# A change to a kernel

A Trainium2 kernel in raw Bass. Each change is traced through the code before it is run; then its result is given, and at the end why.

## The inputs

From the reference program:

~~~python
D_MODEL = 1024
BATCH = 1
SEQ = 2048
DEPTH = 1
MIX_WIDTH = D_MODEL
RET_HEADS = 8
RET_WIDTH = MIX_WIDTH // 2
RET_V_DIM = RET_WIDTH // RET_HEADS
RET_QK_DIM = RET_V_DIM // 2
RET_CHUNK = 128
RET_ROT_BASE = 10000.0
ATT_HEADS = 8
ATT_WIDTH = MIX_WIDTH - RET_WIDTH
ATT_HEAD_DIM = ATT_WIDTH // ATT_HEADS
DILATED_PATTERNS = ((128, 1), (512, 4), (2048, 16))
ATT_BLOCK = 128
ROPE_THETA = 500000.0
ROPE_DIM = ATT_HEAD_DIM // 4
D_FF = -(-8 * D_MODEL // (3 * 256)) * 256
RMS_EPS = 1e-6
GN_EPS = 1e-5
PROJ_SPLITS = (RET_HEADS * RET_QK_DIM, RET_HEADS * RET_QK_DIM, RET_WIDTH, RET_WIDTH,
               ATT_WIDTH, ATT_WIDTH, ATT_WIDTH)
PROJ_WIDTH = sum(PROJ_SPLITS)
kernel_name = 'hybrid_retention_dilated_attn_block'
_drawn_inputs = setup_inputs
def setup_inputs(seed: int = 0) -> dict:
    key = jax.random.key(seed)
    ks = jax.random.split(key, 12)
    def gain(k):
        return 1.0 + 0.05 * jax.random.normal(k, (DEPTH, D_MODEL), jnp.float32)
    x = jax.random.normal(ks[0], (BATCH, SEQ, D_MODEL), jnp.float32)
    offsets = jax.random.randint(ks[1], (BATCH, 1), 0, 4096, dtype=jnp.int32)
    positions = (jnp.arange(SEQ, dtype=jnp.int32)[None, :] + offsets).astype(jnp.int32)
    w_in = jax.random.normal(ks[2], (DEPTH, D_MODEL, PROJ_WIDTH), jnp.float32) * D_MODEL ** -0.5
    w_out = jax.random.normal(ks[3], (DEPTH, MIX_WIDTH, D_MODEL), jnp.float32) * MIX_WIDTH ** -0.5
    w_gate = jax.random.normal(ks[4], (DEPTH, D_MODEL, D_FF), jnp.float32) * D_MODEL ** -0.5
    w_up = jax.random.normal(ks[5], (DEPTH, D_MODEL, D_FF), jnp.float32) * D_MODEL ** -0.5
    w_down = jax.random.normal(ks[6], (DEPTH, D_FF, D_MODEL), jnp.float32) * D_FF ** -0.5
    return {'x': x, 'positions': positions, 'w_in': w_in, 'w_out': w_out,
            'g_pre_mix': gain(ks[7]), 'g_post_mix': gain(ks[8]),
            'g_pre_ffn': gain(ks[9]), 'g_post_ffn': gain(ks[10]),
            'w_gate': w_gate, 'w_up': w_up, 'w_down': w_down}
def setup_inputs(seed=0):
    import zlib
    import numpy as np
    out = dict(_drawn_inputs(seed))
    spreads = {}
    factors = {}
    for name, (base, spread) in spreads.items():
        noise = np.random.default_rng([zlib.crc32(name.encode()), seed]).standard_normal(out[name].shape)
        drawn = base * np.exp(spread * noise) if base else spread * noise
        out[name] = __import__('jax').numpy.asarray(drawn.astype(out[name].dtype))
    for name, factor in factors.items():
        out[name] = (out[name] * factor).astype(out[name].dtype)
    return out
~~~

## The kernel

This version passes the check below. Parts that the changes do not touch are left out, as marked.

~~~python
import math
from contextlib import ExitStack
import concourse.bass as bass
from concourse import mybir
F32 = mybir.dt.float32
F32R = mybir.dt.float32r
I32 = mybir.dt.int32
ACT = mybir.ActivationFunctionType
ALU = mybir.AluOpType
AX = mybir.AxisListType
P = 128
SEQ = 2048
DM = 1024
KT = DM // P
CHUNKS = SEQ // P
# ... lines 16 to 18 left out
ATT_HEADS, ATT_D = 8, 64
# ... lines 20 to 30 left out
AO_W = 2 * ATT_D + 4
# ... lines 32 to 35 left out
    def sb(self, name, shape, dt=F32, side="left"):
        return self.ctx.enter_context(self.nc.sbuf_tensor(f"{self.phase}_{name}", shape, dt, side=side))
    def ps(self, name, shape, dt=F32):
# ... lines 39 to 55 left out
FRAME = 8192
FRAMES = 1664
AREA = FRAMES + 17 * FRAME
def near_buffers(nc, s, q, k):
    def place(name, at):
        return nc.alloc_sbuf_tensor_at(f"{name}_{s}", [P, SEQ], F32R, offset=at)
# ... lines 62 to 81 left out
def project(nc, D, first):
# ... lines 83 to 87 left out
    with ExitStack() as ctx:
        m = Mem(nc, ctx, "pr")
        def place(name, shape, at, dt=F32):
            return nc.alloc_sbuf_tensor_at(name, shape, dt, offset=at)
# ... lines 92 to 103 left out
        w_hi, w_lo, w_raw = ([place(f"pr_{name}{s}", [P, KT, P], AREA + (9 + 2 * s + at) * 4096, dt) for s in range(2)]
# ... lines 105 to 110 left out
        later = [FRAMES + n * FRAME for n in range(6)]
# ... lines 112 to 124 left out
        v_w_loaded = m.sems("v_w_loaded", KT)
# ... lines 126 to 144 left out
        with nc.Block() as block:
            @block.sync
            def _(sp):
# ... lines 148 to 173 left out
                sp.wait_ge(v_split, KT)
# ... lines 175 to 249 left out
            def _(dve):
                def split_tile(pos, s):
                    t = 2 * pos + s
                    dve.wait_ge(w_loaded[s], 16 * pos + 16)
                    nc.vector.tensor_copy(w_hi[s][:], w_raw[s][:]).then_inc(hi_split, 1)
                    dve.wait_ge(hi_split, t + 1)
                    nc.vector.tensor_tensor(w_lo[s][:], w_raw[s][:], w_hi[s][:].bitcast(F32), ALU.subtract).then_inc(split, 1)
                def split_v_w(i, ks):
                    for k in ks:
                        dve.wait_ge(v_hi_split, KT * i + k + 1)
                        nc.vector.tensor_tensor(v_lo[i][:, k], v_raw[i][:, k], v_hi[i][:, k].bitcast(F32),
                                                ALU.subtract).then_inc(v_split, 1)
# ... lines 262 to 273 left out
                def low(c):
                    t = bass.ts(c, P)
                    dve.wait_ge(h_hi_done, c + 1)
                    nc.vector.tensor_tensor(hT_lo[:, :, t], tp[:, c % 2], hT_hi[:, :, t].bitcast(F32), ALU.subtract).then_inc(h_lo_done, 1)
# ... lines 278 to 322 left out
                def lows(pos, i):
                    a = 8 * (pos - ATT0) + i
                    dve.wait_ge(hi_done, a + 1)
                    nc.vector.tensor_tensor(lo[:, i % 2, :], rows[:, i % NR, :], hi[:, i % 2, :].bitcast(F32), ALU.subtract).then_inc(lo_done, 1)
# ... lines 327 to 358 left out
            def _(pe):
# ... lines 360 to 384 left out
                for c in range(CHUNKS):
# ... lines 386 to 393 left out
                    values(0, c, range(KT // 2, KT)).then_inc(group_done, 1)
                    if c == 0:
                        transposes(2)
                pe.wait_ge(v_split, 2 * KT)
                for c in range(CHUNKS):
# ... lines 399 to 402 left out
                    values(1, c, range(KT)).then_inc(group_done, 1)
# ... lines 404 to 490 left out
            def _(pool):
# ... lines 492 to 505 left out
                for n, (kind, c) in enumerate((("ret", 2), ("att", 0))):
# ... lines 507 to 511 left out
                    for half in range(2):
                        h = slice(half * SEQ // 2, (half + 1) * SEQ // 2)
                        for value in turns_parts():
                            then(nc.gpsimd.tensor_scalar(part[:], turns[:, h], value, None, ALU.mult))
                            then(nc.gpsimd.tensor_tensor(angle[:, h], angle[:, h], part[:], ALU.subtract))
# ... lines 517 to 536 left out
def attention_blocks():
    out = []
    for p, d in enumerate(PATTERNS):
# ... lines 540 to 543 left out
def attention(nc, D, bank, first, mixed):
    blocks = attention_blocks()
    NB = len(blocks)
    NU = ATT_HEADS // 2
    ALL = NU * NB
    SCALE = ATT_D ** -0.5
    NS, AHEAD, TURNED, KEPT = 3, 4, 3, 6
    QUAD = 4
    QUADS = ALL // QUAD
    RING = 16
    SUMS, LEAST = (0, 2 * ATT_D + 1), 2 * ATT_D + 2
    NEAR = CHUNKS
    m = Mem(nc, None, "at")
    ident, mask, vblk = (first[n] for n in ("ident", "mask", "vblk"))
    def place(name, shape, frame, offset=0, dt=F32):
        return nc.alloc_sbuf_tensor_at(f"at_{name}", shape, dt, offset=FRAMES + frame * FRAME + offset)
    q_by4 = place("q_by4", [P, 2, SEQ], 6, dt=F32R)
    k_by4 = place("k_by4", [P, 2, 2, SEQ], 8, dt=F32R)
    q_by16 = place("q_by16", [P, 2, SEQ], 12, dt=F32R)
    prob = place("prob", [P, 4, 2, 2 * P], 14)
    probT = place("probT", [P, KEPT, 2, 2, P], 22)
    oT = place("oT", [P, 2, QUAD * P], 15)
    orow = place("orow", [P, RING, AO_W], 15, 6144)
    s_ps = bank[:, 0:NS, :].rearrange("p n (h k) -> p n h k", h=2)
    t_ps = bank[:, NS:NS + TURNED, :].rearrange("p n (h b q) -> p n h b q", h=2, b=2)
    oT_ps = bank[:, NS + TURNED, :]
    o_ps = bank[:, 7, :].rearrange("p (n c) -> p n c", n=QUAD)
    consts, qk_first, qk_rest, v_loaded = (first[n] for n in ("consts", "qk_first", "qk_rest", "v_loaded"))
    permuted = m.sem("permuted")
    scored, maxed, exped = m.sem("scored"), m.sem("maxed"), m.sem("exped")
# ... lines 574 to 577 left out
    stored = m.sems("stored", RING)
# ... lines 579 to 588 left out
        _, t0, d, before = blocks[j]
# ... lines 590 to 596 left out
    def sync(sp):
        def store(u, j):
# ... lines 599 to 601 left out
            sp.dma_start(dst[:, bass.ds(u * AO_W, AO_W)], orow[:, j % RING, :]).then_inc(stored[j % RING], 16)
# ... lines 603 to 696 left out
    def vector(dve):
# ... lines 698 to 711 left out
        def copy_out(q):
            dve.wait_ge(turned_back, q + 1)
            at = QUAD * q % RING
            nc.vector.tensor_copy(orow[:, at:at + QUAD, 1:1 + 2 * ATT_D], o_ps[:]).then_inc(o_copied, 1)
        LIFT, OUT = 8, 11
        for n in range(ALL):
# ... lines 718 to 723 left out
            dve.wait_ge(stored[n % RING], 16 * (n // RING) + 16)
# ... lines 725 to 797 left out
    mixed["rows_stored"] = [(sem, 16 * (NU * NB // RING) + 16) for sem in stored]
    spent = [sem for sem in m.given if sem not in stored]
    return spent + [consts, qk_first, qk_rest] + v_loaded + first["row_free"]
WIDE = FRAMES + 22 * FRAME
# ... lines 802 to 805 left out
def mix(nc, D, ident, bank):
# ... lines 807 to 812 left out
    def place(name, shape, at, dt=F32):
        return nc.alloc_sbuf_tensor_at(f"mx_{name}", shape, dt, offset=at)
# ... lines 815 to 817 left out
    w_hi = place("w_hi", [P, KT, DM], frame(4), F32R)
    w_lo = place("w_lo", [P, KT, DM], frame(8), F32R)
    mT_hi = [place(f"mT_hi{i}", [P, KT, P], frame(13 - i), F32R) for i in range(2)]
    mT_lo = [place(f"mT_lo{i}", [P, KT, P], frame(13 - i, 4096), F32R) for i in range(2)]
# ... lines 822 to 838 left out
    weight = place("weight", [P, 3, 8], WIDE + 28160)
# ... lines 840 to 843 left out
    hT = place("hT", [P, KT, P], WIDE + 34816)
# ... lines 845 to 855 left out
    names = ("waited consts w_split w_hi_split zeroed turned k_done q_dec_ready "
             "scored prob_done output kv_done kv_masked state_done squared var_sum var_done "
             "rooted ret_done maxed differed exped dens_done sum_done recip_done weighted parted parts_a att_done "
             "mix_turned gated hi_a hi_b lo_a lo_b y0_done y_done y_sq y_mean y_root y_lifted x1_done half_set x_sq x_mean x_root "
             "h2_done h_turned h_copied").split()
    S = {n: m.sem(n) for n in names}
    qkv_loaded, att_loaded = m.sems("qkv_loaded", 2), m.sems("att_loaded", 2)
    x_loaded = m.sems("x_loaded", 2)
    x1_stored, h_stored = m.sem("x1_stored"), m.sem("h_stored")
    late_consts, gains_loaded, w_loaded = m.sem("late_consts"), m.sem("gains_loaded"), m.sem("w_loaded")
    CONSTS = 3
    bounds = {}
    LAG_MIX, LAG_OUT, LAG_H = 1, 2, 3
    FIRST, LAST = LAG_H + 1, CHUNKS - 2
    def steps(eng, step, then=None):
        for c in range(FIRST):
            step(c, c % 2, lambda lag, c=c: 0 <= c - lag < CHUNKS)
        with eng.Fori(0, (LAST - FIRST) // 2) as it:
            for s in range(2):
                step(2 * it + (FIRST + s), s, lambda lag: True)
        for c in range(LAST, CHUNKS + LAG_H - 1):
# ... lines 877 to 879 left out
    def later(d):
        return not isinstance(d, int) or d > 0
    def wait_loaded(eng, sem, c, s, each):
        if isinstance(c, int):
# ... lines 884 to 894 left out
    def turn_h(pe, d):
        pe.wait_ge(S["h2_done"], d + 1)
        pe.wait_ge(S["h_copied"], d)
        for i in range(KT):
            last = nc.tensor.transpose(tp[:, i, :], h2[:, i * P:(i + 1) * P], ident[:])
        last.then_inc(S["h_turned"], 1)
    def lift_y(dve, d, half):
        dve.wait_ge(S["y_sq"], 2 * d + 1 + half)
        if half == 0 and later(d):
# ... lines 904 to 906 left out
        nc.vector.tensor_tensor(x1[:, cols], y_ps[:, half, :], gain_mix[:, cols], ALU.mult).then_inc(S["y_lifted"], 1)
    def make_x1(dve, d, s):
# ... lines 909 to 912 left out
        dve.wait_ge(S["y_lifted"], 2 * d + 2)
        wait_loaded(dve, x_loaded[s], d, s, 1)
        nc.vector.scalar_tensor_tensor(x1[:], x1[:], ssq[:, 1:2], xin[:, s], ALU.mult, ALU.add).then_inc(S["x1_done"], 1)
    def make_h2(dve, d):
# ... lines 917 to 919 left out
        if later(d):
            dve.wait_ge(S["h_turned"], d)
        nc.vector.scalar_tensor_tensor(h2[:], x1[:], ssq[:, 3:4], gain_ffn[:], ALU.mult, ALU.mult).then_inc(S["h2_done"], 1)
    def square_y(act, d):
        act.wait_ge(S["y_done"], d + 1)
# ... lines 925 to 968 left out
    def early_vector(dve, j, permuted, all_permuted):
# ... lines 970 to 972 left out
        if j >= 24 and j % 2 == 0 and j < 42 and j != 32:
            k = (j - 24) // 2 - (j > 32)
            nc.vector.tensor_copy(w_hi[:, k, :], w_out[:, k, :]).then_inc(S["w_hi_split"], 1)
# ... lines 976 to 980 left out
    def early_gpsimd(pool):
        nc.gpsimd.memset(minus_half[:], -0.5).then_inc(S["half_set"], 1)
        for k in range(KT):
            pool.wait_ge(S["w_hi_split"], k + 1)
            nc.gpsimd.tensor_tensor(w_lo[:, k, :], w_out[:, k, :], w_hi[:, k, :].bitcast(F32),
                                    ALU.subtract).then_inc(S["w_split"], 1)
# ... lines 987 to 990 left out
    def sync(sp, fed):
# ... lines 992 to 1001 left out
        def step(c, s, on):
# ... lines 1003 to 1011 left out
            if on(LAG_OUT):
                sp.dma_start(xin[:, s], D["x"][bass.ts(c - LAG_OUT, P), :]).then_inc(x_loaded[s], 16)
# ... lines 1014 to 1022 left out
        steps(sp, step, lambda c: fed["load_early"](sp, c))
    def tensor(pe):
        def step(c, s, on):
            def turn_mix():
# ... lines 1027 to 1032 left out
                else:
                    pe.wait_ge(S["h_copied"], c - LAG_H)
# ... lines 1035 to 1039 left out
            def products():
                first = not later(c)
                for u in range(NU):
# ... lines 1043 to 1052 left out
                    nc.tensor.matmul(flat[:, at:at + HU * RET_DV], q_dec[:, u, :], state[:, s, u, :], start=u == 0, stop=False,
                                     skip_group_check=True)
                    for h in range(HU):
                        e = slice(at + h * RET_DV, at + (h + 1) * RET_DV)
                        last = nc.tensor.matmul(flat[:, e], probT[:, u, h, :], values(s)[:, e], start=False,
                                                stop=u == NU - 1 and h == HU - 1, skip_group_check=True)
# ... lines 1059 to 1062 left out
                for u in range(NU):
                    for h in range(HU):
                        v = values(s)[:, (u * HU + h) * RET_DV:(u * HU + h + 1) * RET_DV]
                        rows = slice(h * RET_DK, (h + 1) * RET_DK)
                        last = nc.tensor.matmul(kv_ps[rows, u, :], k_dec[:, u, rows], v, start=True, stop=True,
                                                tile_position=(0, h * RET_DK), skip_group_check=True)
                last.then_inc(S["kv_done"], 1)
            if on(0):
                wait_loaded(pe, qkv_loaded[s], c, s, 3)
                if later(c):
                    if on(LAG_H + 1):
                        pe.wait_ge(S["h_copied"], c - LAG_H)
                    elif on(LAG_MIX + 1):
# ... lines 1076 to 1081 left out
                if later(c):
                    pe.wait_ge(S["prob_done"], 2 * c)
                    pe.wait_ge(S["kv_masked"], c)
                for u in range(NU):
                    for h in range(HU):
                        at = slice(h * RET_DK, (h + 1) * RET_DK)
                        last = nc.tensor.matmul(s_ps[:, u, h], qkv[at, s, 2 + u, :], qkv[at, s, u, :], start=True, stop=True,
                                                tile_position=(h * RET_DK, 0), skip_group_check=True)
                last.then_inc(S["scored"], 1)
            if on(LAG_OUT):
                d = c - LAG_OUT
                if isinstance(c, int) and d == 0:
                    pe.wait_ge(S["w_split"], KT)
                pe.wait_ge(S["lo_b"], d + 1)
                if later(d):
                    pe.wait_ge(S["y_lifted"], 2 * d - 1)
                out_half(0, s).then_inc(S["y0_done"], 1)
            if isinstance(c, int) and c == LAG_MIX:
                products()
                turn_mix()
            else:
                if on(LAG_MIX):
                    turn_mix()
                if on(0):
                    products()
            if on(LAG_H):
                d = c - LAG_H
                pe.wait_ge(S["h2_done"], d + 1)
                if on(LAG_MIX):
                    pe.wait_ge(S["gated"], c)
                    pe.wait_ge(S["lo_a"], c)
                else:
                    pe.wait_ge(S["h_copied"], d)
                for i in range(KT):
                    last = nc.tensor.transpose(tp[:, i, :], h2[:, i * P:(i + 1) * P], ident[:])
                last.then_inc(S["h_turned"], 1)
            if on(LAG_OUT):
                d = c - LAG_OUT
                if later(d):
                    pe.wait_ge(S["y_lifted"], 2 * d)
                out_half(1, s).then_inc(S["y_done"], 1)
        def out_half(half, s):
            n = 0
            for k in range(KT):
                for a, w in ((mT_hi, w_hi), (mT_hi, w_lo), (mT_lo, w_hi)):
                    last = nc.tensor.matmul(y_ps[:, half, :], a[s][:, k, :], w[:, k, half * GROUP:(half + 1) * GROUP],
                                            start=n == 0, stop=n == 3 * KT - 1)
                    n += 1
            return last
        steps(pe, step)
    def vector(dve, fed):
        dve.wait_ge(S["consts"], 16 * CONSTS)
        def step(c, s, on):
            def lowest_parts():
                a = att_in[:, s].rearrange("p a (u n) -> p a u n", n=AO_W)
                lowest = a[:, :, :, 2 * (ATT_D + 1):AO_W]
# ... lines 1138 to 1142 left out
                if later(c):
                    dve.wait_ge(S["parted"], 3 * c)
                least = att_low[:].rearrange("p (u h) -> p u h", h=2).unsqueeze(1).broadcast_to([P, 3, 4, 2])
                nc.vector.tensor_tensor(three(weight), lowest, least, ALU.subtract).then_inc(S["differed"], 1)
            def weights():
                a = att_in[:, s].rearrange("p a (u n) -> p a u n", n=AO_W)
# ... lines 1149 to 1151 left out
                nc.vector.tensor_tensor(three(scaled_sum), three(weight), sums, ALU.mult).then_inc(S["dens_done"], 1)
# ... lines 1153 to 1157 left out
                nc.vector.tensor_tensor(weight[:], weight[:], sum8[:].unsqueeze(1).broadcast_to([P, 3, 8]), ALU.mult).then_inc(S["weighted"], 1)
            def scores():
                dve.wait_ge(S["turned"], c + 1)
                if later(c):
# ... lines 1162 to 1164 left out
                for u in range(NU):
                    if later(c):
                        dve.wait_ge(S["output"], 2 * c + u - 1)
                    nc.vector.tensor_tensor(probT[:, u], s_ps[:, u], decay[:, u], ALU.mult).then_inc(S["prob_done"], 1)
            def states():
                if not later(c):
# ... lines 1171 to 1184 left out
            opening = isinstance(c, int) and c < LAG_OUT
            if on(LAG_H):
                make_x1(dve, c - LAG_H, 1 - s)
                if isinstance(c, int) and c == CHUNKS + 1:
                    fed["after_x1"](dve)
            if on(LAG_MIX):
# ... lines 1191 to 1194 left out
                if later(d):
# ... lines 1196 to 1204 left out
            elif on(0):
# ... lines 1206 to 1208 left out
            if on(LAG_H):
                make_h2(dve, c - LAG_H)
            if on(LAG_MIX):
                d = c - LAG_MIX
                dve.wait_ge(S["mix_turned"], d + 1)
                if later(d):
# ... lines 1215 to 1217 left out
                dve.wait_ge(S["hi_b"], d + 1)
                nc.vector.tensor_tensor(mT_lo[1 - s][:, 4:8, :], tp[:, 4:8, :], mT_hi[1 - s][:, 4:8, :].bitcast(F32),
                                        ALU.subtract).then_inc(S["lo_a"], 1)
                dve.wait_ge(S["hi_a"], d + 1)
                nc.vector.tensor_tensor(mT_lo[1 - s][:, 0:4, :], mixT[:], mT_hi[1 - s][:, 0:4, :].bitcast(F32),
                                        ALU.subtract).then_inc(S["lo_b"], 1)
            if on(LAG_OUT):
                if isinstance(c, int) and c == LAG_OUT:
                    dve.wait_ge(gains_loaded, 32)
                lift_y(dve, c - LAG_OUT, 0)
            if on(0):
                states()
                if later(c):
                    variance()
        steps(dve, step, lambda c: fed["sum_early"](dve, c))
    def scalar(act, fed):
        def step(c, s, on):
            def square_o():
                act.wait_ge(S["output"], 2 * c + 2)
                if later(c):
                    act.wait_ge(S["var_sum"], c)
                nc.scalar.activation(squares[:], o_ps[:], ACT.Square).then_inc(S["squared"], 1)
            opening = isinstance(c, int) and c < LAG_OUT
            if opening:
                square_o()
            if on(LAG_H):
                square_y(act, c - LAG_H)
            if on(0):
                act.wait_ge(S["differed"], c + 1)
                nc.scalar.activation(weight[:], weight[:], ACT.Exp, scale=-1.0).then_inc(S["exped"], 1)
            if on(LAG_H):
                square_x(act, c - LAG_H)
            if on(LAG_OUT):
                d = c - LAG_OUT
                act.wait_ge(S["y0_done"], d + 1)
                if later(d):
# ... lines 1254 to 1256 left out
            if on(LAG_MIX):
                d = c - LAG_MIX
                act.wait_ge(S["mix_turned"], d + 1)
                if not isinstance(c, int) or d > 1:
                    act.wait_ge(S["y_done"], d - 1)
                nc.scalar.activation(mT_hi[1 - s][:, 4:8, :], tp[:, 4:8, :], ACT.Copy).then_inc(S["hi_b"], 1)
                act.wait_ge(S["gated"], d + 1)
                nc.scalar.activation(mT_hi[1 - s][:, 0:4, :], mixT[:], ACT.Copy).then_inc(S["hi_a"], 1)
            if on(0):
                if not opening:
                    square_o()
            if on(LAG_H):
                copy_h(act, c - LAG_H)
        steps(act, step, lambda c: fed["round_early"](act, c))
    def gpsimd(pool):
# ... lines 1272 to 1275 left out
        def step(c, s, on):
# ... lines 1277 to 1311 left out
def ffn(nc, D, bank, mixed):
# ... lines 1313 to 1316 left out
    KH = KT // 2
    BLOCKS = 2 * PARTS
# ... lines 1319 to 1322 left out
    NP = 7
    P1, P2, P6, P5, P7, P4, P3 = range(NP)
    C11, C12, C21, C22 = range(4)
# ... lines 1326 to 1328 left out
    S = mixed["sems"]
    def place(name, shape, at, dt=F32):
        return nc.alloc_sbuf_tensor_at(f"ff_{name}", shape, dt, offset=at)
# ... lines 1332 to 1341 left out
    w_hi = place("w_hi", [P, NP, KH, P], WIDE, F32R)
    w_lo = place("w_lo", [P, NP, KH, P], WIDE + 14336, F32R)
# ... lines 1344 to 1370 left out
    sums_done = m.sem("sums_done")
# ... lines 1372 to 1395 left out
        before = sum(len(PARTS_OF[PRODUCTS[p]]) * len(range(k % 4, PAIRS, 4)) for p in range(o))
# ... lines 1397 to 1404 left out
        for half in range(HALVES):
# ... lines 1406 to 1417 left out
    def weight(i, s):
        near, far = slice(0, KH), slice(KH, KT)
        return {P1: raw[s][:, near, 0:P], P2: raw[s][:, far, 0:P], P6: sums[:, s, 1], P5: sums[:, s, 0],
                P7: raw[s][:, near, P:PW], P4: raw[s][:, far, P:PW], P3: sums[:, s, 2]}[i]
# ... lines 1422 to 1432 left out
        if half and i in (P5, P7):
            return {P5: b12, P7: b_diff}[i][:]
        return b_sum[i][:]
    def load_early(sp, c):
# ... lines 1437 to 1444 left out
    def sync(sp):
# ... lines 1446 to 1487 left out
        def part(J, half, first, last):
# ... lines 1489 to 1493 left out
            if more:
                sp.wait_ge(w_lo_done[P4], 2 * J + 1)
                taken_up()
                sp.wait_ge(w_lo_done[P3], 2 * J + 1)
# ... lines 1498 to 1501 left out
            if last and half == 0:
                sp.wait_ge(done[P1], BLOCKS)
                load_b(sp, 1, 0)
                sp.wait_ge(done[P2], BLOCKS)
                load_b(sp, 1, 1)
            if last and half:
                sp.wait_ge(w_lo_done[P4], ALL - 1)
                sp.wait_ge(w_lo_done[P3], ALL - 1)
# ... lines 1510 to 1512 left out
            if more:
                sp.wait_ge(w_lo_done[P4], 2 * J + 2)
                taken_up()
                sp.wait_ge(w_lo_done[P3], 2 * J + 2)
# ... lines 1517 to 1524 left out
        for half in range(HALVES):
# ... lines 1526 to 1539 left out
            if half:
                sp.wait_ge(w_lo_done[P4], ALL)
                sp.wait_ge(w_lo_done[P3], ALL)
# ... lines 1543 to 1545 left out
                sp.wait_ge(done[P1], ALL)
# ... lines 1547 to 1550 left out
            if half:
                sp.wait_ge(done[P3], ALL)
# ... lines 1553 to 1575 left out
    def tensor(pe):
# ... lines 1577 to 1589 left out
        def turn(n, s, first, last):
# ... lines 1591 to 1595 left out
            second = isinstance(n, int) and n % BLOCKS == 1
# ... lines 1597 to 1635 left out
        for t in range(TILES):
# ... lines 1637 to 1647 left out
            elif o:
                pe.wait_ge(lifted, TOKENS * (o - 1 - COPIED) + n + 1)
            pe.wait_ge(act_lo_done, t + 1)
            for k in range(PAIRS):
                if n == 0:
                    pe.wait_ge(down_lo_done, PAIRS * o + k + 1)
                for which, (a, w) in enumerate(((act_hi, down_hi), (act_hi, down_lo), (act_lo, down_hi))):
                    last = nc.tensor.matmul(bank[:, ORDER[n], :], a[t % 3][:, k, :], w[o % 2][k][:],
                                            start=k == 0 and which == 0, stop=k == PAIRS - 1 and which == 2)
            last.then_inc(tile_done, 1)
    def high(act, i, n, s):
        if i in (P1, P2, P4):
            act.wait_ge(raw_loaded[s], 8 * (n - s) + 16)
        else:
            act.wait_ge(sums_done, 4 * n + {P5: 1, P7: 2, P6: 3, P3: 4}[i])
        nc.scalar.activation(w_hi[:, i], weight(i, s), ACT.Copy).then_inc(w_hi_done[i], 1)
    def high_down(act, o, k):
# ... lines 1665 to 1668 left out
        of = down_sum[k] if PRODUCTS[o] in (P5, P6) else down_raw[o % 2][k]
        if o > 1:
            act.wait_ge(tile_done, TOKENS * (o - 1))
        elif o:
            act.wait_ge(done[P3], ALL)
        else:
            act.wait_ge(done[P1], ALL) if k > 6 else act.wait_ge(w_lo_done[P4], ALL - 1 + (k > 4)) if k > 2 else None
# ... lines 1676 to 1681 left out
    def high_b(act, i, half):
        act.wait_ge(*{P1: (b_loaded[0], 16 * half + 16), P2: (b_loaded[1], 16 * half + 16), P6: (summed, 3 * half + 2),
                      P5: (summed, 3 * half + 1), P7: (diff_done, half + 1), P4: (summed, 3 * half + 3),
                      P3: (b_loaded[3], 16 * half + 16)}[i])
        if half:
            act.wait_ge(done[i], BLOCKS)
        nc.scalar.activation(b_hi[i][:], unsplit(i, half), ACT.Copy).then_inc(b_hi_done, 1)
    def round_early(act, c):
        if c == CHUNKS:
            act.wait_ge(S["att_done"], CHUNKS)
            high(act, P1, 0, 0)
            high_b(act, P1, 0)
            high(act, P2, 0, 0)
        elif c == CHUNKS + 1:
            act.wait_ge(S["lo_b"], CHUNKS)
            high_b(act, P2, 0)
            for i in (P6, P5, P7):
                high(act, i, 0, 0)
    def scalar(act):
        def silu(n, c, of):
# ... lines 1702 to 1704 left out
        def begin(half):
            if half == 0:
                mixed["square_y"](act, CHUNKS - 1)
                high_b(act, P6, 0)
        def first_turn():
            act.wait_ge(done[P1], 1)
            act.wait_ge(S["y_lifted"], 2 * CHUNKS)
            snap(0, 0)
            high_b(act, P5, 0)
            mixed["square_x"](act, CHUNKS - 1)
            act.wait_ge(done[P6], 1)
            act.wait_ge(S["h2_done"], CHUNKS)
            snap(1, 0)
            high(act, P1, 1, 1)
            mixed["copy_h"](act, CHUNKS - 1)
            high_b(act, P7, 0)
            high_b(act, P4, 0)
            high(act, P4, 0, 0)
            act.wait_ge(done[P2], 1)
            high(act, P2, 1, 1)
            act.wait_ge(c11_done, 1)
            silu(0, C11, gated[:, C11, :])
            act.wait_ge(done[P7], 1)
            snap(2, 0)
            high_b(act, P3, 0)
            high(act, P3, 0, 0)
            high(act, P6, 1, 1)
            act.wait_ge(done[P5], 1)
            high(act, P5, 1, 1)
            high(act, P7, 1, 1)
        def turn(n, s, first, last):
            if isinstance(n, int) and n == 0:
                first_turn()
                return
            act.wait_ge(done[P1], n + 1)
# ... lines 1740 to 1742 left out
            if not last:
                high(act, P1, n + 1, 1 - s)
# ... lines 1745 to 1754 left out
            if not last:
                act.wait_ge(done[P2], n + 1)
                high(act, P2, n + 1, 1 - s)
            closing = isinstance(n, int) and n == BLOCKS - 1
            if s:
                if closing:
                    high_b(act, P1, 1)
# ... lines 1762 to 1764 left out
            if started(n):
                act.wait_ge(done[P3], n)
            high(act, P3, n, s)
            if not first and s:
                act.wait_ge(c12_done, n)
                silu(n - 1, C12, gated[:, C12, :])
# ... lines 1771 to 1773 left out
            act.wait_ge(done[P6], n + 1)
# ... lines 1775 to 1786 left out
            act.wait_ge(done[P7], n + 1)
# ... lines 1788 to 1850 left out
    def low(dve, i, n, s):
        dve.wait_ge(w_hi_done[i], n + 1)
        nc.vector.tensor_tensor(w_lo[:, i], weight(i, s), w_hi[:, i].bitcast(F32), ALU.subtract).then_inc(w_lo_done[i], 1)
    def sum_down(dve, o, k):
# ... lines 1855 to 1859 left out
        if i in (P6, P4):
            dve.wait_ge(down_lo_done, PAIRS * (o - 1) + k + 1)
        if i == P5:
            dve.wait_ge(a_sum_done, 4 * HALVES * PARTS)
            for of in (P5, P7):
                dve.wait_ge(stored[of], 16 * HALVES * PARTS)
        if i in (P5, P7):
            nc.vector.tensor_tensor((down_sum[k] if i == P5 else raw)[:], raw[:], down_other[k % 4][:], ALU.subtract).then_inc(down_summed, 1)
        elif i == P6:
            nc.vector.tensor_tensor(down_sum[k][:], raw[:], down_sum[k][:], ALU.subtract).then_inc(down_summed, 1)
        else:
            nc.vector.tensor_tensor(raw[:], raw[:], down_sum[k][:], ALU.subtract).then_inc(down_summed, 1)
    def low_down(dve, o, k):
        of = down_sum[k] if PRODUCTS[o] in (P5, P6) else down_raw[o % 2][k]
        dve.wait_ge(down_hi_done, PAIRS * o + k + 1)
        nc.vector.tensor_tensor(down_lo[o % 2][k][:], of[:], down_hi[o % 2][k][:].bitcast(F32), ALU.subtract).then_inc(down_lo_done, 1)
    def low_act(dve, t):
        dve.wait_ge(act_hi_done, t + 1)
        nc.vector.tensor_tensor(act_lo[t % 3][:], act_raw[t % 3][:], act_hi[t % 3][:].bitcast(F32), ALU.subtract).then_inc(act_lo_done, 1)
    def low_b(dve, i, half):
        dve.wait_ge(b_hi_done, NP * half + i + 1)
        nc.vector.tensor_tensor(b_lo[i][:], unsplit(i, half), b_hi[i][:].bitcast(F32),
                                ALU.subtract).then_inc(b_lo_done, 1)
    def add_weights(dve, n, s):
        old = {i: weight(i, s) for i in range(NP)}
        dve.wait_ge(raw_loaded[s], 8 * (n - s) + 16)
        nc.vector.tensor_tensor(old[P5], old[P7], old[P4], ALU.add).then_inc(sums_done, 1)
        dve.wait_ge(sums_done, 4 * n + 1)
        nc.vector.tensor_tensor(old[P7], old[P1], old[P7], ALU.subtract).then_inc(sums_done, 1)
        nc.vector.tensor_tensor(old[P6], old[P5], old[P1], ALU.subtract).then_inc(sums_done, 1)
        dve.wait_ge(sums_done, 4 * n + 3)
        nc.vector.tensor_tensor(old[P3], old[P2], old[P6], ALU.subtract).then_inc(sums_done, 1)
    def first_sum(dve, half):
        dve.wait_ge(b_loaded[0], 16 * half + 16)
        dve.wait_ge(b_loaded[2], 16 * half + 16)
        if half:
            dve.wait_ge(diff_done, 2)
        nc.vector.tensor_tensor(unsplit(P5, half), b12[:] if half else b_sum[P7][:], b_sum[P1][:], ALU.subtract).then_inc(summed, 1)
    def second_sum(dve, half):
        dve.wait_ge(summed, 3 * half + 1)
        dve.wait_ge(b_loaded[3], 16 * half + 16)
        if half:
            dve.wait_ge(done[P6], BLOCKS)
        nc.vector.tensor_tensor(b_sum[P6][:], b22[:], unsplit(P5, half), ALU.subtract).then_inc(summed, 1)
    def third_sum(dve, half):
        dve.wait_ge(summed, 3 * half + 2)
        dve.wait_ge(b_loaded[1], 16 * half + 16)
        if half:
            dve.wait_ge(done[P4], BLOCKS)
        nc.vector.tensor_tensor(b_sum[P4][:], b_sum[P2][:], b_sum[P6][:], ALU.subtract).then_inc(summed, 1)
    def sum_early(dve, c):
        if c == CHUNKS:
            low(dve, P1, 0, 0)
            first_sum(dve, 0)
            add_weights(dve, 0, 0)
        elif c == CHUNKS + 1:
            low_b(dve, P1, 0)
            dve.wait_ge(S["y_done"], CHUNKS - 1)
            third_sum(dve, 0)
            low(dve, P2, 0, 0)
            low_b(dve, P2, 0)
            low(dve, P6, 0, 0)
    def after_x1(dve):
        second_sum(dve, 0)
    def vector(dve):
        def add_acts(n):
# ... lines 1926 to 1928 left out
            if started(n):
                for i in (P5, P7, P6, P3):
                    dve.wait_ge(stored[i], 8 * n)
            nc.vector.tensor_tensor(to[0], at[C12], at[C22], ALU.add).then_inc(a_sum_done, 1)
            nc.vector.tensor_tensor(to[1], at[C11], at[C12], ALU.subtract).then_inc(a_sum_done, 1)
            dve.wait_ge(a_sum_done, 2 * n + 1)
            nc.vector.tensor_tensor(to[2], to[0], at[C11], ALU.subtract).then_inc(a_sum_done, 1)
            dve.wait_ge(a_sum_done, 2 * n + 3)
            nc.vector.tensor_tensor(to[3], at[C21], to[2], ALU.subtract).then_inc(a_sum_done, 1)
        def merge(n, s, c):
            wait, snap, i, of, counted = {C11: (P2, 1, 0, Z, c11_done), C12: (P3, 2, 1, Y, c12_done),
                                          C22: (P5, 3, 2, Y, c22_done)}[c]
            dve.wait_ge(done[wait], n + 1)
            dve.wait_ge(snapped, 3 * n + snap)
            if s and started(n - 1):
                if c == C12:
                    dve.wait_ge(a_sum_done, 2 * (n - 1))
                else:
                    dve.wait_ge(stored[{C11: P1, C22: P4}[c]], 8 * (n - 1))
            to = (gated, up)[s][:, c, :]
            nc.vector.tensor_tensor(to, taken[:, i, :], of[s], ALU.add).then_inc(counted, 1)
            if s:
                dve.wait_ge(counted, n + 1)
                dve.wait_ge(silu_done, 2 * (n - 1) + TURN[c])
                nc.vector.tensor_tensor(to, to, gated[:, c, :], ALU.mult).then_inc(mul_done, 1)
        def direct(n):
            dve.wait_ge(done[P4], n + 1)
            dve.wait_ge(silu_done, 2 * (n - 1) + TURN[C21])
            if started(n - 1):
                dve.wait_ge(stored[P2], 8 * (n - 1))
            nc.vector.tensor_tensor(up[:, C21, :], X[1], gated[:, C21, :], ALU.mult).then_inc(mul_done, 1)
        def begin(half):
            if half == 0:
                mixed["make_x1"](dve, CHUNKS - 1, 1)
                low_b(dve, P6, 0)
        def first_turn():
            low(dve, P5, 0, 0)
            low_b(dve, P5, 0)
            mixed["make_h2"](dve, CHUNKS - 1)
            nc.vector.tensor_tensor(b_sum[P7][:], b22[:], b_sum[P7][:], ALU.subtract).then_inc(diff_done, 1)
            low(dve, P7, 0, 0)
            low(dve, P1, 1, 1)
            dve.wait_ge(S["h_turned"], CHUNKS)
            dve.wait_ge(mixed["x1_stored"], 16 * CHUNKS)
            merge(0, 0, C11)
            low_b(dve, P7, 0)
            low_b(dve, P4, 0)
            low(dve, P4, 0, 0)
            low(dve, P2, 1, 1)
            merge(0, 0, C22)
            low_b(dve, P3, 0)
            low(dve, P3, 0, 0)
            dve.wait_ge(mixed["h_stored"], 16 * CHUNKS)
            add_weights(dve, 1, 1)
            for i in (P6, P5, P7):
                low(dve, i, 1, 1)
        def turn(n, s, first, last):
            if isinstance(n, int) and n == 0:
                first_turn()
                return
            closing = isinstance(n, int) and n == BLOCKS - 1
            opening = isinstance(n, int) and n == BLOCKS
            if isinstance(n, int) and n == BLOCKS - 2:
                for q in (2, 3):
                    dve.wait_ge(b_loaded[q], 32)
                nc.vector.tensor_tensor(b_diff[:], b22[:], b12[:], ALU.subtract).then_inc(diff_done, 1)
            if not last:
                low(dve, P1, n + 1, 1 - s)
            if opening:
                low_b(dve, P4, 1)
            if not first and not s:
                direct(n - 1)
            if not last:
                add_weights(dve, n + 1, 1 - s)
            low(dve, P4, n, s)
            merge(n, s, C11)
            if not last:
                low(dve, P2, n + 1, 1 - s)
            if not first:
                merge(n - 1, 1 - s, C12)
            low(dve, P3, n, s)
            if not s and not first:
                add_acts(n - 2)
            if last:
                low_down(dve, 0, 3)
                low_down(dve, 0, 4)
            if opening:
                low_b(dve, P3, 1)
                add_acts(n - 2)
            if closing:
                first_sum(dve, 1)
                low_b(dve, P1, 1)
                second_sum(dve, 1)
            if not last:
                for i in (P6, P5) if closing else (P6, P5, P7):
                    low(dve, i, n + 1, 1 - s)
            merge(n, s, C22)
            if isinstance(n, int) and n == ALL - 2:
# ... lines 2027 to 2032 left out
        def close(half):
            n = half * BLOCKS + BLOCKS - 1
            if half == 0:
                third_sum(dve, 1)
                low_b(dve, P2, 1)
                direct(n)
                low_b(dve, P6, 1)
                low(dve, P7, n + 1, 0)
                low_b(dve, P5, 1)
                merge(n, 1, C12)
                low_b(dve, P7, 1)
            else:
                direct(n)
                low_down(dve, 0, 7)
                merge(n, 1, C12)
# ... lines 2048 to 2053 left out
        def lift(t):
# ... lines 2055 to 2059 left out
            if PRODUCTS[o] == P6:
                dve.wait_ge(copied, n + 1)
                nc.vector.tensor_tensor(c12, c11, ps, ALU.add).then_inc(lifted, 1)
            elif PRODUCTS[o] == P4:
# ... lines 2064 to 2066 left out
            elif PRODUCTS[o] == P7:
# ... lines 2068 to 2070 left out
            elif PRODUCTS[o] == P3:
                nc.vector.tensor_tensor(c12, c12, ps, ALU.add).then_inc(lifted, 1)
            elif PRODUCTS[o] == P2:
# ... lines 2074 to 2092 left out
        for t in range(TILES + 1):
# ... lines 2094 to 2104 left out
                for k in PAIRS_OF[n]:
                    low_down(dve, o + 1, k)
            if t in FINALS:
                if FINALS[t] < TOKENS:
                    by_gain(FINALS[t], 1)
                finish(FINALS[t])
    return {"sync": sync, "tensor": tensor, "vector": vector, "scalar": scalar, "gpsimd": gpsimd,
            "load_early": load_early, "round_early": round_early, "sum_early": sum_early, "after_x1": after_x1}
INPUTS = ["x", "positions", "w_in", "w_out", "g_pre_mix", "g_post_mix", "g_pre_ffn", "g_post_ffn",
          "w_gate", "w_up", "w_down"]
def tensors(nc, aps, given=()):
    D = {"x": aps["in_x"][0], "positions": aps["in_positions"]}
    if "out" in aps:
        D["out"] = aps["out"][0]
    for n in ("w_in", "w_out", "w_gate", "w_up", "w_down"):
# ... lines 2120 to 2125 left out
    for n, shape in (("projT", (PROJ, SEQ)), ("att_out", (3, SEQ, ATT_HEADS // 2 * AO_W)), ("v_att", (SEQ, WIDTH)), ("v_ret", (SEQ, WIDTH)), ("x1", (SEQ, DM)), ("h", (DM, SEQ)),
# ... lines 2127 to 2134 left out
def build(nc, aps):
    D = tensors(nc, aps)
    with ExitStack() as ctx:
# ... lines 2138 to 2150 left out
        fed = ffn(nc, D, bank, mixed)
        with nc.Block() as block:
            @block.sync
            def _(sp):
                mixed["sync"](sp, fed)
                fed["sync"](sp)
            @block.tensor
            def _(pe):
                mixed["tensor"](pe)
                fed["tensor"](pe)
            @block.vector
            def _(dve):
                mixed["vector"](dve, fed)
                fed["vector"](dve)
# ... lines 2165 to 2172 left out
def constants():
# ... lines 2174 to 2189 left out
    ahead = i[None, :] - i[:, None]
    c["decay"] = np.where(ahead >= 0, np.exp(log_g[:, :, None, None] * np.maximum(ahead, 0.0)), 0.0).transpose(2, 0, 1, 3) * scale
    row = np.arange(P)[:, None] // RET_DK
# ... lines 2193 to 2207 left out
~~~

## The check

Each version is built for the chip and then run in the instruction-level simulator with its race detector on. The run must end, and the outputs must be finite and agree with the reference within bounds. A version can fail by a data race, a semaphore race, a deadlock, NaN or inf, wrong values, a read of memory that it has not written, or a refusal by the build. The simulator fills memory that was never written with NaN and refuses most reads of bytes that still belong to an earlier tile.

## Change 1, to the kernel above

~~~diff
--- before.py
+++ after.py
@@ -550,7 +550,7 @@
     NS, AHEAD, TURNED, KEPT = 3, 4, 3, 6
     QUAD = 4
     QUADS = ALL // QUAD
-    RING = 16
+    RING = 20
     SUMS, LEAST = (0, 2 * ATT_D + 1), 2 * ATT_D + 2
     NEAR = CHUNKS
     m = Mem(nc, None, "at")
@@ -563,7 +563,7 @@
     prob = place("prob", [P, 4, 2, 2 * P], 14)
     probT = place("probT", [P, KEPT, 2, 2, P], 22)
     oT = place("oT", [P, 2, QUAD * P], 15)
-    orow = place("orow", [P, RING, AO_W], 15, 6144)
+    orow = place("orow", [P, RING, AO_W], 15, 4096)
     s_ps = bank[:, 0:NS, :].rearrange("p n (h k) -> p n h k", h=2)
     t_ps = bank[:, NS:NS + TURNED, :].rearrange("p n (h b q) -> p n h b q", h=2, b=2)
     oT_ps = bank[:, NS + TURNED, :]
~~~

### Trace

1. Hunk 1 sets `RING` from 16 to 20. It touches the slots of `orow`, the count of `stored` semaphores (`m.sems("stored", RING)`), the indices `j % RING`, `n % RING` and `QUAD * q % RING`, the wait values with `n // RING`, and `rows_stored`. Hunk 2 moves `orow` from byte 6144 to byte 4096 past the start of frame 15.

2. Space. `oT` is 2·512·4 = 4096 bytes at frame 15, so it ends exactly where `orow` now starts. `AO_W` is 132, so `orow` takes 20·132·4 = 10560 bytes and runs from 4096 to 14656, that is to byte 6464 of frame 16. Before, it ran from 6144 to 14592. `AREA` begins at frame 17, byte 16384 on this scale. No printed placement in `attention` lies in 4096..6144 or 14592..14656. Tenants placed in omitted lines cannot be judged.

3. Does a quad wrap? `at = QUAD * q % RING` gives 0, 4, 8, 12, 16, 0, so `orow[:, at:at + QUAD, ...]` never passes slot 19. That closes.

4. How many blocks are there? The patterns are three and `att_out` has 3·SEQ rows, so blocks of 128 give NB = 48. NU = 4 and ALL = 192. The vector side indexes the ring by the global number n: `stored[n % RING]` and `QUAD * q % RING`. The store uses `orow[:, j % RING, :]` with destination column `u * AO_W`. Elsewhere j indexes `blocks[j]`, so j runs 0..47 and u 0..3. Agreement of n % 16 with j % 16 then means n = 48u + j, since 48 is a multiple of 16.

5. Does that agreement survive 20? 48 % 20 = 8. For u = 0 the slots agree (n = j). At n = 48 (u = 1, j = 0) the vector engine writes slot 8, for `at = 4*12 % 20 = 8`, but `store(1, 0)` reads slot 0 and increments `stored[0]`. Slot 0 then still holds row n = 40. The producer and the consumer have parted.

6. Counts on the semaphores. In the old code `rows_stored` is 16·12 + 16 = 208 against 12 stores (192) per slot. So an omitted opening increment of 16 must exist, and `16 * (n // RING) + 16` means "all earlier stores of this slot". With 20, block u = 0 stores slot 0 at j = 0, 20, 40, which gives 16 + 48 = 64.

7. First reuse after the parting: n = 60, slot 0. Its wait is `dve.wait_ge(stored[0], 16 * 3 + 16)` = 64, already met by the three stores of u = 0. `store(1, 0)` reads slot 0 too, and its completion would make 80, which nothing at n = 60 awaits.

8. Can that store be in flight then? With `OUT = 11`, quad 12 (n = 48..51) is apparently copied out around n = 59 to 62, after which sync may issue `store(1, 0)` to `store(1, 3)` from slots 0..3. At about the same time the vector stream passes the waits for n = 60..63 and writes these slots, later also by `copy_out(15)` with at = 0. The DMA read and the engine writes have no edge between them. The exact call line is left out, but either placement leaves some of slots 0..3 exposed.

9. The same semaphore now carries `store(0, 40)` and `store(1, 0)` without a wait between them on the printed lines. The Trainium skill's DMA page warns that two DMAs in flight on one semaphore can meet a wait with mixed partial increments. That is a second possible complaint at the same place.

10. Does it get to the end? Slot 8 is stored at n = 8, 28, 56, 76, 104, 124, 152, 172. At n = 108 the wait is 16·5 + 16 = 96, which needs five stores, the fifth being that of n = 104. Its quad is copied out only some iterations after 104, by the vector engine itself, behind this wait. At n = 168 the wait needs the store of n = 172, impossible on any schedule. So a hang follows if the run gets so far.

11. The final count fails as well: 192 // 20 = 9 gives 160, while 192 is not a multiple of 20.

12. Weighing: the hang is certain but lies at about n = 108. The unordered reads and overwrites of slots 0..3 come near n = 60, and a detector would meet them earlier. The forecast is a data race on `orow`, with the hang and the mixed semaphore increments as the next likeliest results. The remaining doubt is the omitted sync loop.

Verdict before the run: it fails with a data race (chance of passing: 4 in 100).

### Result

The version failed with a data race.

~~~text
RaceCondition: Single-core race (core 0)
READ(at_orow_3194) without proper synchronization with prior op WRITE(at_orow_3194) which is DVE instruction #552, but this READ is only synchronized with DVE instructions through #547. The current op is SDMA packets on HWDGE queue of SP (qSPDynamicHW) engines 0,1,2,3,4,5,6,7,8,9,10,11,12,13,14,15 (#302 on engine 0).
Prior Instruction I-7337 : DVE TENSOR_TENSOR_REDUCE_ADD_MIN wait:S[at_stored0]>=64 out=[dt.float32@at_prob_3191_set:[[2048, 128], [1, 256]], dt.float32@at_orow_3194_set+130:[[2640, 128], [1, 1]]] in=[dt.float32@fin_psum_bank_set:[[4096, 128], [1, 256]], dt.float32@mask_set:[[256, 128], [1, 256]], 3000000000000000300000000000000, -0.125] isa_opcode=174 verify=True op_name=TENSOR_TENSOR_REDUCE_ADD_MIN rd1_en=True subdim=0 shape=CustomDveShape.TTSS imm2=0.0 row=1 perf_max=0 stateful=False 
Current Instruction I-3348 :  SP DMACopy wait:S[at_o_copied]>=13 out=[dt.float32@att_out_set+132:[[528, 128], [1, 132]]] in=[dt.float32@at_orow_3194_set:[[2640, 128], [1, 132]]] queue=qSPDynamicHW mode=Copy oob_is_err=True cce_op=AluOpType.bypass single_packet=False ant_dge_precooked=True  update:S[at_stored0]+=16
~~~

## Trying a fix

Steps 5 and 8 found this: the message's SP read is `store(1, 0)` from slot 0 after `at_o_copied` >= 13, racing the vector write for n = 60 behind `at_stored0` >= 64. The store needs the global number. Step 11's final count needs a value per slot.

~~~diff
--- before.py
+++ after.py
@@ -600,5 +600,6 @@
             sp.wait_ge(o_copied, NB // QUAD * u + j // QUAD + 1)
             dst = D["att_out"][p, t0:t0 + d * (P - 1) + 1:d, :]
-            sp.dma_start(dst[:, bass.ds(u * AO_W, AO_W)], orow[:, j % RING, :]).then_inc(stored[j % RING], 16)
+            slot = (u * NB + j) % RING
+            sp.dma_start(dst[:, bass.ds(u * AO_W, AO_W)], orow[:, slot, :]).then_inc(stored[slot], 16)
         def unit(u, s, more=True):
             sp.wait_ge(permuted, BY_16 * u + C_PERMUTED)
@@ -796,5 +797,5 @@
             gpsimd(pool)
             mixed["early_gpsimd"](pool)
-    mixed["rows_stored"] = [(sem, 16 * (NU * NB // RING) + 16) for sem in stored]
+    mixed["rows_stored"] = [(sem, 16 * ((ALL - 1 - s) // RING) + 32) for s, sem in enumerate(stored)]
     spent = [sem for sem in m.given if sem not in stored]
     return spent + [consts, qk_first, qk_rest] + v_loaded + first["row_free"]
~~~

`store(1, 0)` now reads slot 8, where quad 12 lands, and each reuse wait counts exactly the earlier stores of its slot. Slots 0 to 11 end at 176 after ten stores, slots 12 to 19 at 160 after nine, each with the opening 16. The vector wait for n = 60 having passed supports that opening. What remains is a left-out index by j, or a left-out tenant of the bytes that `orow` gained; both look less likely than a pass. Chance of passing: 80 in 100.

The patched version passed the check.

The pass confirms the global slot number and the final count per slot, on the simulator only; the patched version was not run on a chip. The patch cures the fault: each DMA reads the slot that its own quad was copied to, with no added wait. It keeps all of the change, `RING = 20` and the moved `orow`, and gives nothing up. No run tested the two hunks apart. The opening 16 rests on left-out lines.

## Why change 1 failed

The rule comes from the code: in this kernel the wait at a slot's reuse counts the stores that increment that slot's `stored` semaphore, so for it to guard the slot both sides must number slots alike. Before the change, 48 = 3·16 made j % 16 and n % 16 equal for n = 48u + j. `o_copied` and `stored` then protected one slot.

The final count has a rule of its own: where the length does not divide all 192 blocks, the slots take different numbers of stores, so one value cannot serve them all. That comes from the arithmetic; no run tested it alone.

By the code a chip is harmed too: the DMA takes the wrong block's row in any order, and the waits later cannot be met (not run).

The trace in hindsight. Step 5 decided it, and step 7 names the pair of the message. Steps 2 and 3 also hold in the patched version: the moved `orow` passed, and a quad never wraps at 20.

Recounted: 10560 bytes ending at 14656; in the failing version slot 8 is stored at eight values of n; 96 is needed at n = 108; 144 at n = 168, whose eighth store is n = 172; slot 8 ends at 16 + 128 = 144, below the final 160.

Step 8 guessed when quad 12 is copied out; the message places it at or before DVE #547. The mixed increments of step 9 rest on left-out sync lines. The hang of steps 10 and 11 was not reached in the failing run. The patched version has neither the index mismatch nor the single final count.

To carry over. When a ring's length changes, check that the producer's and consumer's slot indices still agree if one counts globally and the other restarts per group: either the length divides the group, here 48, or both sides use one and the same numbering, as the patch does with the global number. Then recount the semaphores per slot, since a length that does not divide the total leaves the slots with different final counts.
